# Conv tap split between the vector and pool engines, and the schedule of the memory-norm work inside the first attention loop

A Trainium2 kernel in raw Bass, reviewed for correctness before it was run.

## The reference

~~~python
import math
import jax, jax.numpy as jnp
from jax import lax
import numpy as np
import jax
import jax.numpy as jnp
D_MODEL = 1024
BATCH = 1
SEQ = 1024
DEPTH = 1
D_MIX = D_MODEL
HEAD_DIM = 64
N_Q_HEADS = 8
N_KV_HEADS = 2
Q_PER_KV = N_Q_HEADS // N_KV_HEADS
D_ATTN = N_Q_HEADS * HEAD_DIM
D_CONV = D_MIX - D_ATTN
CONV_WIDTH = 31
WINDOW = 128
BLOCK = 128
N_BUCKETS = 32
MAX_EXACT = N_BUCKETS // 2
MAX_DISTANCE = 128
D_FF = int(math.ceil(8 * D_MODEL / 3 / 256) * 256)
EPS = 1e-6
D_Q = N_Q_HEADS * HEAD_DIM
D_KV = N_KV_HEADS * HEAD_DIM
D_IN = D_Q + 2 * D_KV + 2 * D_CONV
def rms_norm(x, g):
    xf = x.astype(jnp.float32)
    y = xf * lax.rsqrt(jnp.mean(xf * xf, axis=-1, keepdims=True) + EPS)
    return (y * g.astype(jnp.float32)).astype(x.dtype)
def layer_norm(x, g, b):
    xf = x.astype(jnp.float32)
    mu = jnp.mean(xf, axis=-1, keepdims=True)
    var = jnp.mean(jnp.square(xf - mu), axis=-1, keepdims=True)
    y = (xf - mu) * lax.rsqrt(var + EPS)
    return (y * g.astype(jnp.float32) + b.astype(jnp.float32)).astype(x.dtype)
def t5_causal_bucket(dist):
    is_small = dist < MAX_EXACT
    d = jnp.maximum(dist, 1).astype(jnp.float32)
    large = MAX_EXACT + (jnp.log(d / MAX_EXACT) / math.log(MAX_DISTANCE / MAX_EXACT)
                         * (N_BUCKETS - MAX_EXACT)).astype(jnp.int32)
    large = jnp.minimum(large, N_BUCKETS - 1)
    return jnp.where(is_small, dist, large)
def conformer_conv(u, conv_dw, conv_dw_b, conv_ln_g, conv_ln_b, w_conv_pw):
    a, gate = jnp.split(u, 2, axis=-1)
    h = a * jax.nn.sigmoid(gate)
    h = lax.conv_general_dilated(
        h, conv_dw[:, None, :].astype(h.dtype), window_strides=(1,),
        padding=[(CONV_WIDTH - 1, 0)],
        dimension_numbers=("NWC", "WIO", "NWC"),
        feature_group_count=D_CONV) + conv_dw_b
    h = jax.nn.silu(layer_norm(h, conv_ln_g, conv_ln_b))
    return h @ w_conv_pw
def sliding_window_attention(q, k, v, attn_sinks, rel_bias):
    B, S = q.shape[0], q.shape[1]
    nb = S // BLOCK
    qb = q.reshape(B, nb, BLOCK, N_KV_HEADS, Q_PER_KV, HEAD_DIM)
    pad = ((0, 0), (BLOCK, 0), (0, 0), (0, 0))
    kp, vp = jnp.pad(k, pad), jnp.pad(v, pad)
    def band(t):
        prev = t[:, :S].reshape(B, nb, BLOCK, N_KV_HEADS, HEAD_DIM)
        cur = t[:, BLOCK:].reshape(B, nb, BLOCK, N_KV_HEADS, HEAD_DIM)
        return jnp.concatenate([prev, cur], axis=2)
    kb, vb = band(kp), band(vp)
    scale = 1.0 / math.sqrt(HEAD_DIM)
    s = jnp.einsum("bnqhgd,bnkhd->bnhgqk", qb, kb).astype(jnp.float32) * scale
    qi = jnp.arange(BLOCK)[:, None]
    kj = jnp.arange(2 * BLOCK)[None, :]
    dist = qi + BLOCK - kj
    in_band = (dist >= 0) & (dist < WINDOW)
    bucket = t5_causal_bucket(jnp.maximum(dist, 0))
    bias = rel_bias.astype(jnp.float32)[bucket]
    bias = jnp.transpose(bias, (2, 0, 1)).reshape(N_KV_HEADS, Q_PER_KV, BLOCK, 2 * BLOCK)
    blk = jnp.arange(nb)[:, None, None]
    valid = in_band[None] & ((blk > 0) | (kj[None] >= BLOCK))
    s = jnp.where(valid[None, :, None, None], s + bias, -jnp.inf)
    sink = attn_sinks.astype(jnp.float32).reshape(N_KV_HEADS, Q_PER_KV, 1, 1)
    m = jnp.maximum(jnp.max(s, axis=-1, keepdims=True), sink)
    p = jnp.exp(s - m)
    denom = jnp.sum(p, axis=-1, keepdims=True) + jnp.exp(sink - m)
    p = (p / denom).astype(v.dtype)
    o = jnp.einsum("bnhgqk,bnkhd->bnqhgd", p, vb)
    return o.reshape(B, S, N_Q_HEADS * HEAD_DIM)
def first_inputs(seed: int = 0) -> dict:
    key = jax.random.key(seed)
    ks = jax.random.split(key, 20)
    f = jnp.float32
    nrm = lambda k, shp, sc: jax.random.normal(k, shp, f) * sc
    gain = lambda k, n: 1.0 + 0.05 * jax.random.normal(k, (n,), f)
    return {
        "x": jax.random.normal(ks[0], (BATCH, SEQ, D_MODEL), f),
        "mix_pre_g": gain(ks[1], D_MODEL),
        "mix_post_g": gain(ks[2], D_MODEL),
        "ffn_pre_g": gain(ks[3], D_MODEL),
        "ffn_post_g": gain(ks[4], D_MODEL),
        "w_in": nrm(ks[5], (D_MODEL, D_IN), D_MODEL ** -0.5),
        "conv_dw": nrm(ks[6], (CONV_WIDTH, D_CONV), CONV_WIDTH ** -0.5),
        "conv_dw_b": nrm(ks[7], (D_CONV,), 0.02),
        "conv_ln_g": gain(ks[8], D_CONV),
        "conv_ln_b": nrm(ks[9], (D_CONV,), 0.02),
        "w_conv_pw": nrm(ks[10], (D_CONV, D_CONV), D_CONV ** -0.5),
        "attn_sinks": nrm(ks[11], (N_Q_HEADS,), 0.5),
        "rel_bias": nrm(ks[12], (N_BUCKETS, N_Q_HEADS), 0.5),
        "w_out": nrm(ks[13], (D_MIX, D_MODEL), D_MIX ** -0.5),
        "w_gate": nrm(ks[14], (D_MODEL, D_FF), D_MODEL ** -0.5),
        "w_up": nrm(ks[15], (D_MODEL, D_FF), D_MODEL ** -0.5),
        "w_down": nrm(ks[16], (D_FF, D_MODEL), D_FF ** -0.5),
    }
def first_block(x, mix_pre_g, mix_post_g, ffn_pre_g, ffn_post_g, w_in, conv_dw, conv_dw_b,
              conv_ln_g, conv_ln_b, w_conv_pw, attn_sinks, rel_bias, w_out,
              w_gate, w_up, w_down):
    B, S, _ = x.shape
    h = x
    for _layer in range(DEPTH):
        hn = rms_norm(h, mix_pre_g)
        proj = hn @ w_in
        q = proj[..., :D_Q].reshape(B, S, N_Q_HEADS, HEAD_DIM)
        k = proj[..., D_Q:D_Q + D_KV].reshape(B, S, N_KV_HEADS, HEAD_DIM)
        v = proj[..., D_Q + D_KV:D_Q + 2 * D_KV].reshape(B, S, N_KV_HEADS, HEAD_DIM)
        u = proj[..., D_Q + 2 * D_KV:]
        attn_out = sliding_window_attention(q, k, v, attn_sinks, rel_bias)
        conv_out = conformer_conv(u, conv_dw, conv_dw_b, conv_ln_g, conv_ln_b, w_conv_pw)
        mixed = jnp.concatenate([attn_out, conv_out], axis=-1) @ w_out
        h = h + rms_norm(mixed, mix_post_g)
        hn = rms_norm(h, ffn_pre_g)
        ff = (jax.nn.silu(hn @ w_gate) * (hn @ w_up)) @ w_down
        h = h + rms_norm(ff, ffn_post_g)
    return h
CHUNK = 64
Q_BLOCK = 128
MEM_LEN = 256
MLA_HEADS = 4
MLA_Q_RANK = 256
MLA_KV_RANK = 128
MLA_NOPE = 64
MLA_ROPE = 32
MLA_V = 128
ROPE_THETA = 10000.0
FOX_HEADS = 4
FOX_DIM = 64
CHK_HEADS = 4
CHK_DIM = 64
CHK_LEFT = 8
BAND = (CHK_LEFT + 1) * CHUNK
REL_MAX = 128
REL_SIZE = (CHUNK - 1) + REL_MAX + 1
A_WIDTH = MLA_HEADS * MLA_V
B_WIDTH = FOX_HEADS * FOX_DIM
C_WIDTH = CHK_HEADS * CHK_DIM
MIX_WIDTH = A_WIDTH + B_WIDTH + C_WIDTH
IN_SIZES = (MLA_Q_RANK, MLA_KV_RANK, MLA_ROPE,
            B_WIDTH, B_WIDTH, B_WIDTH, FOX_HEADS,
            C_WIDTH, C_WIDTH, C_WIDTH)
IN_WIDTH = sum(IN_SIZES)
IN_SPLIT_POINTS = tuple(int(v) for v in np.cumsum(IN_SIZES)[:-1])
CROSS_HEADS = 4
CROSS_DIM = 128
CROSS_WIDTH = CROSS_HEADS * CROSS_DIM
FFN_HIDDEN = ((-(-(8 * D_MODEL) // 3) + 255) // 256) * 256
def _rmsnorm(x, g):
    xf = x.astype(jnp.float32)
    y = xf * lax.rsqrt(jnp.mean(xf * xf, axis=-1, keepdims=True) + EPS)
    return (y * g.astype(jnp.float32)).astype(x.dtype)
def _rope_tables(seq):
    pos = jnp.arange(seq, dtype=jnp.float32)
    inv = ROPE_THETA ** (-jnp.arange(0, MLA_ROPE, 2, dtype=jnp.float32) / MLA_ROPE)
    ang = pos[:, None] * inv[None, :]
    return jnp.cos(ang), jnp.sin(ang)
def _rope(x, cos, sin):
    xf = x.astype(jnp.float32)
    x1, x2 = jnp.split(xf, 2, axis=-1)
    return jnp.concatenate([x1 * cos - x2 * sin, x1 * sin + x2 * cos], axis=-1).astype(x.dtype)
def _split_blocks(a, block):
    b, s = a.shape[:2]
    return jnp.moveaxis(a.reshape((b, s // block, block) + a.shape[2:]), 1, 0)
def _merge_blocks(a):
    nb, b, blk = a.shape[:3]
    return jnp.moveaxis(a, 0, 1).reshape(b, nb * blk, -1)
def _mla(c_q, c_kv, k_rope, q_norm, w_uq, kv_norm, w_ukv, cos, sin):
    b, s, _ = c_q.shape
    q = (_rmsnorm(c_q, q_norm) @ w_uq).reshape(b, s, MLA_HEADS, MLA_NOPE + MLA_ROPE)
    q_nope, q_pe = jnp.split(q, [MLA_NOPE], axis=-1)
    q = jnp.concatenate([q_nope, _rope(q_pe, cos[:, None], sin[:, None])], axis=-1)
    kv = (_rmsnorm(c_kv, kv_norm) @ w_ukv).reshape(b, s, MLA_HEADS, MLA_NOPE + MLA_V)
    k_nope, v = jnp.split(kv, [MLA_NOPE], axis=-1)
    k_pe = _rope(k_rope, cos, sin)
    k = jnp.concatenate(
        [k_nope, jnp.broadcast_to(k_pe[:, :, None, :], (b, s, MLA_HEADS, MLA_ROPE))], axis=-1)
    scale = (MLA_NOPE + MLA_ROPE) ** -0.5
    k_chunk = jnp.arange(s) // CHUNK
    def attend(args):
        qb, idx = args
        q_chunk = (idx * Q_BLOCK + jnp.arange(Q_BLOCK)) // CHUNK
        sc = jnp.einsum('bqhd,bkhd->bhqk', qb, k, preferred_element_type=jnp.float32) * scale
        sc = jnp.where(k_chunk[None, :] <= q_chunk[:, None], sc, -jnp.inf)
        p = jax.nn.softmax(sc, axis=-1).astype(v.dtype)
        return jnp.einsum('bhqk,bkhd->bqhd', p, v)
    out = lax.map(attend, (_split_blocks(q, Q_BLOCK), jnp.arange(s // Q_BLOCK)))
    return _merge_blocks(out)
def _fox(q, k, v, f_logit, f_bias):
    b, s, _ = q.shape
    q = q.reshape(b, s, FOX_HEADS, FOX_DIM)
    k = k.reshape(b, s, FOX_HEADS, FOX_DIM)
    v = v.reshape(b, s, FOX_HEADS, FOX_DIM)
    log_f = jax.nn.log_sigmoid(f_logit.astype(jnp.float32) + f_bias.astype(jnp.float32))
    cum = jnp.cumsum(log_f, axis=1)
    cum_k = jnp.transpose(cum, (0, 2, 1))
    scale = FOX_DIM ** -0.5
    k_pos = jnp.arange(s)
    def attend(args):
        qb, cq, idx = args
        q_pos = idx * Q_BLOCK + jnp.arange(Q_BLOCK)
        sc = jnp.einsum('bqhd,bkhd->bhqk', qb, k, preferred_element_type=jnp.float32) * scale
        sc = sc + jnp.transpose(cq, (0, 2, 1))[..., None] - cum_k[:, :, None, :]
        sc = jnp.where(k_pos[None, :] <= q_pos[:, None], sc, -jnp.inf)
        p = jax.nn.softmax(sc, axis=-1).astype(v.dtype)
        return jnp.einsum('bhqk,bkhd->bqhd', p, v)
    out = lax.map(attend, (_split_blocks(q, Q_BLOCK), _split_blocks(cum, Q_BLOCK),
                           jnp.arange(s // Q_BLOCK)))
    return _merge_blocks(out)
def _chunk_rel(q, k, v, rel_table):
    b, s, _ = q.shape
    q = q.reshape(b, s, CHK_HEADS, CHK_DIM)
    k = k.reshape(b, s, CHK_HEADS, CHK_DIM)
    v = v.reshape(b, s, CHK_HEADS, CHK_DIM)
    pad = CHK_LEFT * CHUNK
    kp = jnp.pad(k, ((0, 0), (pad, 0), (0, 0), (0, 0)))
    vp = jnp.pad(v, ((0, 0), (pad, 0), (0, 0), (0, 0)))
    qi = jnp.arange(CHUNK)
    ki = jnp.arange(BAND)
    rel = qi[:, None] + pad - ki[None, :]
    rel_idx = jnp.clip(rel, -(CHUNK - 1), REL_MAX) + (CHUNK - 1)
    bias = rel_table[:, rel_idx].astype(jnp.float32)
    scale = CHK_DIM ** -0.5
    def attend(args):
        qc, idx = args
        start = idx * CHUNK
        kb = lax.dynamic_slice_in_dim(kp, start, BAND, axis=1)
        vb = lax.dynamic_slice_in_dim(vp, start, BAND, axis=1)
        valid = (start - pad + ki) >= 0
        sc = jnp.einsum('bqhd,bkhd->bhqk', qc, kb, preferred_element_type=jnp.float32) * scale
        sc = jnp.where(valid, sc + bias[None], -jnp.inf)
        p = jax.nn.softmax(sc, axis=-1).astype(vb.dtype)
        return jnp.einsum('bhqk,bkhd->bqhd', p, vb)
    out = lax.map(attend, (_split_blocks(q, CHUNK), jnp.arange(s // CHUNK)))
    return _merge_blocks(out)
def _cross(h, m, w_cq, w_ckv, w_co):
    b, s, _ = h.shape
    n = m.shape[1]
    q = (h @ w_cq).reshape(b, s, CROSS_HEADS, CROSS_DIM)
    k, v = jnp.split(m @ w_ckv, 2, axis=-1)
    k = k.reshape(b, n, CROSS_HEADS, CROSS_DIM)
    v = v.reshape(b, n, CROSS_HEADS, CROSS_DIM)
    sc = jnp.einsum('bshd,bmhd->bhsm', q, k, preferred_element_type=jnp.float32) * (CROSS_DIM ** -0.5)
    p = jax.nn.softmax(sc, axis=-1).astype(v.dtype)
    o = jnp.einsum('bhsm,bmhd->bshd', p, v).reshape(b, s, CROSS_WIDTH)
    return o @ w_co
def second_inputs(seed: int = 0) -> dict:
    key = jax.random.key(seed)
    ks = jax.random.split(key, 24)
    def nrm(k, shape, fan_in):
        return jax.random.normal(k, shape, jnp.float32) * (fan_in ** -0.5)
    def gain(k, shape):
        return 1.0 + 0.05 * jax.random.normal(k, shape, jnp.float32)
    L = DEPTH
    return {
        'x': jax.random.normal(ks[0], (BATCH, SEQ, D_MODEL), jnp.float32),
        'mem': jax.random.normal(ks[1], (BATCH, MEM_LEN, D_MODEL), jnp.float32),
        'norm_mix': gain(ks[2], (L, D_MODEL)),
        'w_in': nrm(ks[3], (L, D_MODEL, IN_WIDTH), D_MODEL),
        'q_norm': gain(ks[4], (L, MLA_Q_RANK)),
        'w_uq': nrm(ks[5], (L, MLA_Q_RANK, MLA_HEADS * (MLA_NOPE + MLA_ROPE)), MLA_Q_RANK),
        'kv_norm': gain(ks[6], (L, MLA_KV_RANK)),
        'w_ukv': nrm(ks[7], (L, MLA_KV_RANK, MLA_HEADS * (MLA_NOPE + MLA_V)), MLA_KV_RANK),
        'f_bias': jax.random.uniform(ks[8], (L, FOX_HEADS), jnp.float32, minval=1.0, maxval=4.0),
        'rel_bias': 0.3 * jax.random.normal(ks[9], (L, CHK_HEADS, REL_SIZE), jnp.float32),
        'out_norm': gain(ks[10], (L, MIX_WIDTH)),
        'w_o': nrm(ks[11], (L, MIX_WIDTH, D_MODEL), MIX_WIDTH),
        'norm_cross': gain(ks[12], (L, D_MODEL)),
        'norm_mem': gain(ks[13], (L, D_MODEL)),
        'w_cq': nrm(ks[14], (L, D_MODEL, CROSS_WIDTH), D_MODEL),
        'w_ckv': nrm(ks[15], (L, D_MODEL, 2 * CROSS_WIDTH), D_MODEL),
        'w_co': nrm(ks[16], (L, CROSS_WIDTH, D_MODEL), CROSS_WIDTH),
        'norm_ffn': gain(ks[17], (L, D_MODEL)),
        'w_gu': nrm(ks[18], (L, D_MODEL, 2 * FFN_HIDDEN), D_MODEL),
        'w_down': nrm(ks[19], (L, FFN_HIDDEN, D_MODEL), FFN_HIDDEN),
        'final_norm': gain(ks[20], (D_MODEL,)),
    }
def second_block(x, mem, norm_mix, w_in, q_norm, w_uq, kv_norm, w_ukv, f_bias, rel_bias,
              out_norm, w_o, norm_cross, norm_mem, w_cq, w_ckv, w_co, norm_ffn, w_gu,
              w_down, final_norm):
    s = x.shape[1]
    cos, sin = _rope_tables(s)
    for l in range(DEPTH):
        h = _rmsnorm(x, norm_mix[l])
        proj = h @ w_in[l]
        (c_q, c_kv, k_rope, fq, fk, fv, f_logit, cq, ck, cv) = jnp.split(
            proj, IN_SPLIT_POINTS, axis=-1)
        ya = _mla(c_q, c_kv, k_rope, q_norm[l], w_uq[l], kv_norm[l], w_ukv[l], cos, sin)
        yb = _fox(fq, fk, fv, f_logit, f_bias[l])
        yc = _chunk_rel(cq, ck, cv, rel_bias[l])
        ga, gb, gc = jnp.split(out_norm[l], [A_WIDTH, A_WIDTH + B_WIDTH])
        y = jnp.concatenate([_rmsnorm(ya, ga), _rmsnorm(yb, gb), _rmsnorm(yc, gc)], axis=-1)
        x = x + y @ w_o[l]
        x = x + _cross(_rmsnorm(x, norm_cross[l]), _rmsnorm(mem, norm_mem[l]),
                       w_cq[l], w_ckv[l], w_co[l])
        h = _rmsnorm(x, norm_ffn[l])
        gate, up = jnp.split(h @ w_gu[l], 2, axis=-1)
        x = x + (jax.nn.silu(gate) * up) @ w_down[l]
    return _rmsnorm(x, final_norm)
def setup_inputs(seed=0):
    out = dict(first_inputs(seed))
    for name, value in second_inputs(seed + 1).items():
        if name != "x":
            out[name + "_2"] = value
    return out
def reference(
    x, mix_pre_g, mix_post_g, ffn_pre_g, ffn_post_g, w_in, conv_dw, conv_dw_b, conv_ln_g,
    conv_ln_b, w_conv_pw, attn_sinks, rel_bias, w_out, w_gate, w_up, w_down, mem_2, norm_mix_2,
    w_in_2, q_norm_2, w_uq_2, kv_norm_2, w_ukv_2, f_bias_2, rel_bias_2, out_norm_2, w_o_2,
    norm_cross_2, norm_mem_2, w_cq_2, w_ckv_2, w_co_2, norm_ffn_2, w_gu_2, w_down_2,
    final_norm_2,
):
    x = first_block(
        x, mix_pre_g, mix_post_g, ffn_pre_g, ffn_post_g, w_in, conv_dw, conv_dw_b, conv_ln_g,
        conv_ln_b, w_conv_pw, attn_sinks, rel_bias, w_out, w_gate, w_up, w_down,
    )
    return second_block(
        x, mem_2, norm_mix_2, w_in_2, q_norm_2, w_uq_2, kv_norm_2, w_ukv_2, f_bias_2,
        rel_bias_2, out_norm_2, w_o_2, norm_cross_2, norm_mem_2, w_cq_2, w_ckv_2, w_co_2,
        norm_ffn_2, w_gu_2, w_down_2, final_norm_2,
    )
_drawn_inputs = setup_inputs
def setup_inputs(seed=0):
    import zlib
    import numpy as np
    out = dict(_drawn_inputs(seed))
    spreads = {}
    factors = {'attn_sinks': 8.0,
     'q_norm_2': 6.653,
     'norm_cross_2': 8.0,
     'norm_mem_2': 8.0,
     'norm_ffn_2': 2.757}
    for name, (base, spread) in spreads.items():
        noise = np.random.default_rng([zlib.crc32(name.encode()), seed]).standard_normal(out[name].shape)
        drawn = base * np.exp(spread * noise) if base else spread * noise
        out[name] = jnp.asarray(drawn.astype(out[name].dtype))
    for name, factor in factors.items():
        out[name] = (out[name] * factor).astype(out[name].dtype)
    return out
~~~

## The kernel before

This version passed the check below.

Parts that the change does not touch are left out, as marked.

~~~python
import math
from contextlib import ExitStack
import numpy as np
import concourse.bass as bass
from concourse import mybir
F32 = mybir.dt.float32
F32R = mybir.dt.float32r
ACT = mybir.ActivationFunctionType
ALU = mybir.AluOpType
AX = mybir.AxisListType
S = 1024
D = 1024
NT = 8
FF = 2816
NF = FF // 128
EPS = 1e-6
NEG = -1e30
TAPS = 31
KB = 1024
class Queue:
    def __init__(self, sem):
        self.sem, self.items, self.count, self.met, self.own = sem, [], 0, {}, 0
# ... lines 23 to 100 left out
def build(nc, ctx, I, out_dram):
    BASE = 16512
    RING = 5
# ... lines 104 to 109 left out
    BIG = off["big"]
# ... lines 111 to 114 left out
    def sem(name):
        return ctx.enter_context(nc.semaphore(name))
    PE, AC, DV, PL, SP = (Queue(sem("s_" + n)) for n in ("pe", "act", "dve", "pool", "sp"))
    def mark():
        return PE.last() + AC.last() + DV.last() + PL.last()
    P = ctx.enter_context(nc.psum_tensor("P", [128, 8, 512], F32))
    PF = P[:, :, :].rearrange("p b n -> p (b n)")
# ... lines 122 to 128 left out
    WH = [sb(f"wh{i}", [128, 1024], off["wh"] + 4 * KB * i, F32R) for i in range(RING)]
    WL = [sb(f"wl{i}", [128, 1024], off["wl"] + 4 * KB * i, F32R) for i in range(RING)]
    AH = sb("ah", [128, 8, 1024], off["ah"], F32R)
    AL = sb("al", [128, 8, 1024], off["al"], F32R)
# ... lines 133 to 163 left out
    h1 = nc.dram_tensor("h1", (S, D), F32, kind="Internal").ap()
    h2 = nc.dram_tensor("h2", (S, D), F32, kind="Internal").ap()
    h3 = nc.dram_tensor("h3", (S, D), F32, kind="Internal").ap()
    h4 = nc.dram_tensor("h4", (S, D), F32, kind="Internal").ap()
    kv_dram = nc.dram_tensor("kv_dram", (2, 128, 1024), F32, kind="Internal").ap()
    sk1 = nc.dram_tensor("sk1", (8, 128 * 384), F32, kind="Internal")
    sk2 = nc.dram_tensor("sk2", (4, 128 * 768), F32, kind="Internal")
# ... lines 171 to 202 left out
    RT = D ** -0.5
# ... lines 204 to 371 left out
    GB = [big(f"gb{i}", [128, 1024], 72 + 4 * i) for i in range(2)]
    XR = [Place(big(f"xr{i}", [128, 1024], 80 + 4 * i)) for i in range(2)]
    HT = [Place(big(f"ht{i}", [128, 1024], 4 * i)) for i in range(2)]
    XN = [Place(big(f"xn{i}", [128, 1024], at)) for i, at in enumerate((8, 12, 56, 60))]
    class Passage:
# ... lines 377 to 393 left out
        def keep(self, t, b, tok, *waits):
            if self.g_post is None:
                t_m = cp(M0[t][:, :], b.ap, tok, self.after, *waits)
            else:
                s, v = col(), col()
                t_s = act(M0[t][:, :], b.ap, ACT.Square, tok, self.after, *waits, scale=RT, accum_out=s)
                t_m = tt(M0[t][:, :], b.ap, GB[0][:, 0:512], ALU.mult, t_s, self.t_gb[0])
                self.ss0[t] = (v, ts(v, s, EPS, None, ALU.add, None, t_s))
            b.free = [t_m]
            self.m0[t] = t_m
        def a(self, t, b, tok):
# ... lines 405 to 410 left out
            below = self.t_h[t - 1] if t in (2, 3) else None
            t_s = act(j.ap[:, 0:512], b.ap, ACT.Square, tok, j.free, below, scale=RT, accum_out=s)
            self.t_a = t_s
            self.r1[t] = inv_rms(s, v0, t_s, t_v0)
        def b(self, t, b, tok):
            H, X = HT[t % 2], XR[t % 2]
# ... lines 417 to 430 left out
        def squares(self, t):
            H, s = HT[t % 2], col()
            t_s = act(XN[t % 4].ap[:, :], H.ap[:, :], ACT.Square, self.t_h[t], XN[t % 4].free, scale=RT, accum_out=s)
            H.free = [t_s]
            if self.h is not None:
                H.free.append(l_h[t % 2].start(AC, self.h[128 * t:128 * t + 128, :], H.ap[:, :], self.t_h[t]))
            self.r2[t] = inv_rms(s, epsc[:, 0:1], t_s)
        def c(self, t):
            r, t_r = self.r2[t]
            X, H = XN[t % 4], HT[t % 2]
# ... lines 441 to 448 left out
    def token_stage(order, slot, col_tok, passage, extra=None, keep_waits=()):
# ... lines 450 to 509 left out
        if not passage.final:
            for t in range(5, NT):
                pending.append(lambda t=t: passage.d(t))
    def softmax_rows(src, dst, n, nm, t_nm, waits=(), scale=1.0):
        rs = col()
        return rs, act(dst, src, ACT.Exp, t_nm, *waits, bias=nm, accum_out=rs)
    SGT = [sb(f"sg{i}", [128, 512], off["sg"] + 2 * KB * i) for i in range(2)]
    SGR = Ring([Place(t) for t in SGT])
# ... lines 518 to 533 left out
    stat0 = {}
    def square0(t):
        X, N = x0[t % 6], n0[t % 4]
        s = col()
        t_s = act(N.ap[:, :], X.ap[:, :], ACT.Square, t_x0[t], N.free, scale=RT, accum_out=s)
        stat0[t] = inv_rms(s, epsc[:, 0:1], t_s)
    def norm0(t):
        X, N = x0[t % 6], n0[t % 4]
        r, t_r = stat0[t]
        t_n = stt(N.ap[:, :], X.ap[:, :], r, GB[1][:, :], ALU.mult, ALU.mult, t_r, t_g0)
        X.free = [t_n]
        load0(t + 6)
        return t_n
    load0(0)
    t_g0 = l_gb[1].start(SP, GB[1][:, :], I["mix_pre_g"].partition_broadcast(128))
    for t in range(1, 4):
        load0(t)
    load_chunk()
    load_chunk()
    for t in range(4, 6):
        load0(t)
    l_misc.start(SP, cw[0:31, :], I["conv_dw"])
    for i, name in enumerate(("conv_dw_b", "conv_ln_g", "conv_ln_b")):
        l_misc.start(SP, cw[31 + i:32 + i, :], I[name].rearrange("(a n) -> a n", a=1))
    l_misc.start(SP, oh1[:, :], I["c_oh1"])
    l_misc.start(SP, rb1[0:32, :], I["rel_bias"])
    l_misc.start(SP, oh2a[:, :], I["c_oh2"][0:128, :])
    l_misc.start(SP, oh2b[:, :], I["c_oh2"][128:192, :])
    rel2 = I["rel_bias_2"][0]
    l_misc.start(SP, rb2a[:, :], rel2[:, 0:128].rearrange("h r -> r h"), allow_slow_non_contiguous=True)
    l_misc.start(SP, rb2b[:, :], rel2[:, 128:192].rearrange("h r -> r h"), allow_slow_non_contiguous=True)
    t_misc = l_misc.start(SP, sinks[:, :], I["attn_sinks"].partition_broadcast(128))
    t_n0 = {}
    for t in range(3):
        square0(t)
    t_n0[0] = norm0(0)
    for t in range(4):
        if t + 1 < 4:
            t_n0[t + 1] = norm0(t + 1)
        n0[t].free = [turn_in(n0[t].ap, 8, t, 0, t_n0[t])]
        if t == 0:
            square0(3)
        if t in (0, 2):
            send_chunk()
    square0(4)
    square0(5)
    for t in range(4, NT):
        t_n0[t] = norm0(t)
        if t < 6:
            square0(t + 2)
    def turn0(t):
        n0[t % 4].free = [turn_in(n0[t % 4].ap, 8, t, 0, t_n0[t])]
    for t in range(4, NT):
        pending.append(lambda t=t: turn0(t))
    def bias_tables():
        b, g = take_bank(), SGR.take()
        t_m = mm(b.ap[0:8, 0:383], rb1[0:33, :], oh1[:, :], True, True, t_misc, ones_row, b.free, inc=True)
        t_c = cp(g.ap[0:8, 0:383], b.ap[0:8, 0:383], t_m, g.free)
        b.free = [t_c]
        g.free = [l_sk[0].start(SP, bass.AP(sk1, 0, [[128 * 384, 8], [384, 128], [1, 383]]),
                               g.ap[0:8, 0:383].unsqueeze(1).to_broadcast([8, 128, 383]), t_c)]
        for i, (a, n) in enumerate(((0, 512), (512, 255))):
            b, g = take_bank(), SGR.take()
            mm(b.ap[0:4, 0:n], rb2a[:, :], oh2a[:, a:a + n], True, False, t_misc, b.free)
            t_m = mm(b.ap[0:4, 0:n], rb2b[:, :], oh2b[:, a:a + n], False, True, inc=True)
            t_c = cp(g.ap[0:4, 0:n], b.ap[0:4, 0:n], t_m, g.free)
            b.free = [t_c]
            g.free = [l_sk[1 + i].start(SP, bass.AP(sk2, a, [[128 * 768, 4], [768, 128], [1, n]]),
                                   g.ap[0:4, 0:n].unsqueeze(1).to_broadcast([4, 128, n]), t_c)]
    q1 = big("q1", [128, 4, 1024], 0)
    kp1 = big("kp1", [128, 4, 1024], 16)
    v1 = big("v1", [128, 8, 128], 32)
    hp = big("hp", [128, 4, 1054], 36)
    acc = big("acc", [128, 4, 1024], 52.5)
    b1 = big("b1", [128, 8, 256], 68.5)
    s1 = [Place(big(f"s1_{i}", [128, 2, 256], 76.5 + 2 * i)) for i in range(3)]
    v1t = big("v1t", [128, 1024], 76.5)
    pt1 = [Place(big(f"pt1_{i}", [128, 4, 128], 82.5 + 2 * i)) for i in range(2)]
    o1s = [Place(t) for t in SGT]
    cwt = big("cwt", [128, 4, 34], 86.5)
    b = take_bank()
    for c in range(4):
        t_m = tr(b.ap[:, 34 * c:34 * c + 34], cw[0:34, 128 * c:128 * c + 128], t_misc, b.free, inc=(c == 3))
    t_cw = cp(cwt[:, :, :], b.ap[:, 0:136].rearrange("p (c w) -> p c w", c=4), t_m, x0[5].free)
    b.free = [t_cw]
    first = []
    t_hp0 = DV.put(lambda e: e.memset(hp[:, :, 0:30], 0.0))
    t_nsink = ts(nsink[:, :], sinks[:, :], -1.0, None, ALU.mult, None, t_misc)
    taps = []
    tap_last = {}
    POOL_TAPS = 8
    def tap_steps(c, t_h):
        state = [None]
        def step(w):
            def go():
                src = hp[:, c, w:w + 1024]
                if w == 0:
                    state[0] = ts(acc[:, c, :], src, cwt[:, c, 0:1], cwt[:, c, 31:32], ALU.mult, ALU.add,
                                  t_h, t_cw, t_hp0, first)
                else:
                    state[0] = stt(acc[:, c, :], src, cwt[:, c, w:w + 1], acc[:, c, :], ALU.mult, ALU.add, state[0])
                tap_last[c] = state[0]
            return go
        more = [step(w) for w in range(TAPS - POOL_TAPS if c == 3 else TAPS)]
        mixed = []
        while taps or more:
            mixed += taps[0:1] + more[0:1]
            del taps[0:1], more[0:1]
        taps.extend(mixed)
    def some_taps(n):
        for _ in range(min(n, len(taps))):
            taps.pop(0)()
    prod = Ring([Place(big(f"prod{i}", [128, 512], 80.5 + 2 * i)) for i in range(3)])
    ptaps = []
    p_acc = [None, None]
    def pool_taps(t_h):
        def step(w, hf):
            def go():
                src, dst = hp[:, 0, w + 512 * hf:w + 512 * hf + 512], acc[:, 0, 512 * hf:512 * hf + 512]
                if w == 0:
                    p_acc[hf] = act(dst, src, ACT.Identity, t_h, t_cw, t_hp0, first, scale=cwt[:, 0, 0:1],
                                    bias=cwt[:, 0, 31:32])
                    return
                g = prod.take()
                t_p = act(g.ap[:, :], src, ACT.Copy, g.free, first, scale=cwt[:, 0, w:w + 1])
                p_acc[hf] = PL.put(lambda e: e.tensor_tensor(dst, dst, g.ap[:, :], ALU.add), t_p, p_acc[hf])
                g.free = [p_acc[hf]]
            return go
        ptaps.extend(step(w, hf) for w in range(TAPS) for hf in range(2))
    def spare(n=4):
        some_taps(n)
        for _ in range(min(3, len(ptaps))):
            ptaps.pop(0)()
    for c in range(4):
        sg = {}
        def gate(th, b, tok):
            g = SGR.take()
            sg[th] = (g, act(g.ap[:, :], b.ap, ACT.Sigmoid, tok, g.free))
            return [sg[th][1]]
        t_hc = []
        def glu(th, b, tok):
            g, t_g = sg[th]
            t = tt(hp[:, c, 30 + 512 * th:542 + 512 * th], b.ap, g.ap[:, :], ALU.mult, tok, t_g)
            g.free = [t]
            t_hc.append(t)
            return [t]
        feature_group([gate, glu], spare)
        if c == 0:
            bias_tables()
            t_skew = flatten([l.last() for l in l_sk])
            first += mark() + l_xr[0].last() + l_xr[1].last() + t_skew
            t_b1 = l_bias.start(SP, b1[:, :, :], bass.AP(sk1, 127, [[383, 128], [128 * 384, 8], [1, 256]]), first)
            pool_taps(t_hc)
        else:
            tap_steps(c, t_hc)
    t_kz = []
    for g in range(2):
        for s_ in range(2):
            z = 64 * (1 - s_)
            t_kz.append(DV.put(lambda e, i=2 * g + s_, z=z: e.memset(kp1[z:z + 64, i, :], 0.0), first))
    t_k1 = []
    def k_out(th, b, tok):
        cs = slice(512 * th, 512 * th + 512)
        t = []
        for g in range(2):
            for s_ in range(2):
                o, i = kp1[64 * s_:64 * s_ + 64, 2 * g + s_, cs], b.ap[64 * g:64 * g + 64, :]
                t.append(act(o, i, ACT.Copy, tok, first))
        t_k1.extend(t)
        return t
    feature_group([k_out], spare)
    t_vt = []
    def v_out(th, b, tok):
        t = act(v1t[:, 512 * th:512 * th + 512], b.ap, ACT.Copy, tok, first)
        t_vt.append(t)
        return [t]
    feature_group([v_out], spare)
    t_v1 = []
    def v_turn():
        for g in range(2):
            b = take_bank()
# ... lines 715 to 722 left out
    def q_out(m):
        def go(th, b, tok):
            t = act(q1[:, m, 512 * th:512 * th + 512], b.ap, ACT.Copy, tok, first, scale=0.125)
            t_q1[m] = t
            return [t]
# ... lines 728 to 735 left out
    def attention(steps, scores, soft, turn, values):
        n = len(steps)
        for i in range(n + 3):
# ... lines 739 to 748 left out
            some_taps(1)
            for due, fn in list(later):
                if due <= i:
                    later.remove((due, fn))
                    fn()
        while later:
            later.pop(0)[1]()
    later = []
    sc_banks = banks[0:3]
    tr_banks = Ring(banks[3:5])
# ... lines 759 to 765 left out
    def sc1(i):
        n, g = steps1[i]
        W = 128 if n == 0 else 256
# ... lines 769 to 776 left out
    def so1(i):
# ... lines 778 to 783 left out
        for j in range(2):
            h = 2 * g + j
            t_x = DV.put(lambda e, j=j, h=h: e.tensor_tensor_reduce(
                out=s.ap[:, j, 0:W], in0=b.ap[:, 256 * j:256 * j + W], in1=b1[:, h, 256 - W:256], scale=1.0,
                scalar=NEG, op0=ALU.add, op1=ALU.max, accum_out=mx[:, j:j + 1]), d["sc"], t_b1, s.free)
        b.free = [t_x]
        t_n = stt(nm, mx, -1.0, nsink[:, 2 * g:2 * g + 2], ALU.mult, ALU.min, t_x, t_nsink)
        t_d = tt(es, nm, sinks[:, 2 * g:2 * g + 2], ALU.add, t_n)
        for j in range(2):
            t_e = act(s.ap[:, j, 0:W], s.ap[:, j, 0:W], ACT.Exp, t_n, bias=nm[:, j:j + 1],
                      accum_out=rows[n]["rs"][:, 2 * g + j:2 * g + j + 1])
        rows[n]["t"].append(act(rows[n]["es"][:, 2 * g:2 * g + 2], es, ACT.Exp, t_d))
        d["p"] = t_e
# ... lines 797 to 803 left out
                t_m = tr(b.ap[:, 128 * (nb * j + kb):128 * (nb * j + kb) + 128], s.ap[:, j, 128 * kb:128 * kb + 128],
                         d["p"], b.free, inc=(j == 1 and kb == nb - 1))
        s.free = [t_m]
        o, v = pt.ap[:, 0:2 * nb, :], b.ap[:, 0:256 * nb].rearrange("p (k c) -> p k c", c=128)
        t_c = cp(o, v, t_m, pt.free) if i % 3 == 0 else act(o, v, ACT.Copy, t_m, pt.free)
        b.free = [t_c]
        d["pt"] = t_c
    def va1(i):
        n, g = steps1[i]
        d = st[i]
        W, pt, ob = d["W"], pt1[i % 2], o_banks[n % 2]
        nb, kv = W // 128, g // 2
        for j in range(2):
            for kb in range(nb):
                h = 2 * g + j
                t_m = mm(ob.ap[:, 64 * h:64 * h + 64], pt.ap[:, nb * j + kb, :],
                         v1[:, n + 1 - nb + kb, 64 * kv:64 * kv + 64], kb == 0, kb == nb - 1,
                         d["pt"], t_v1, ob.free if g == 0 else None, inc=(j == 1 and kb == nb - 1))
        pt.free = [t_m]
        if g == 3:
            r = rows[n]
            den, rden, o1 = col(8), col(8), o1s[n % 2]
            t_d = tt(den, r["rs"], r["es"], ALU.add, r["t"], AC.last())
            t_r = DV.put(lambda e: e.reciprocal(rden, den), t_d)
            t_o = tt(o1.ap[:, :].rearrange("p (h d) -> p h d", h=8), ob.ap.rearrange("p (h d) -> p h d", h=8),
                     rden.unsqueeze(2).to_broadcast([128, 8, 64]), ALU.mult, t_r, t_m, o1.free)
            ob.free = [t_o]
            def turn_y():
                bank_turn[0] = 7
                col_ready[n] = []
                o1.free = [turn_in(o1.ap, 4, n, 0, t_o)]
            later.append((i + 6, turn_y))
    def last_q():
        bank_turn[0] = 5
        feature_group([q_out(3)], lambda: some_taps(2))
    later.append((0, last_q))
    later.append((0, lambda: mem_load()))
    pool_acc = [sb(f"pool_acc{i}", [128, 512], off["ah"] + (4 * i + 2) * KB) for i in range(2)]
    pool_prod = Ring([Place(sb(f"pool_prod{i}", [128, 512], off["al"] + (4 * i + 2) * KB)) for i in range(2)])
    t_pa = [None, None]
    def pool_tap(w, hf):
        src, o, k = hp[:, 3, w + 512 * hf:w + 512 * hf + 512], pool_acc[hf], cwt[:, 3, w:w + 1]
        if w == TAPS - POOL_TAPS:
            t_pa[hf] = PL.put(lambda e: e.tensor_scalar(o[:, :], src, k, None, ALU.mult), t_hc, t_cw, t_hp0, swa0)
            return
        g = pool_prod.take()
        t_p = PL.put(lambda e: e.tensor_scalar(g.ap[:, :], src, k, None, ALU.mult), g.free, swa0)
        t_pa[hf] = PL.put(lambda e: e.tensor_tensor(o[:, :], o[:, :], g.ap[:, :], ALU.add), t_p, t_pa[hf])
        g.free = [t_pa[hf]]
    def pool_sum():
        some_taps(len(taps))
        for hf in range(2):
            cs = slice(512 * hf, 512 * hf + 512)
            tap_last[3 + hf] = tt(acc[:, 3, cs], acc[:, 3, cs], pool_acc[hf][:, :], ALU.add, t_pa[hf], tap_last[3])
        for t in range(4, NT):
            col_free[t] = col_free[t] + [tap_last[3], tap_last[4]]
    for x in range(2 * POOL_TAPS):
        later.append((1 + x, lambda x=x: pool_tap(TAPS - POOL_TAPS + x // 2, x % 2)))
    later.append((2 * POOL_TAPS + 1, pool_sum))
    yc1 = [Place(big(f"yc1_{i}", [128, 512], 36 + 2 * i)) for i in range(NT)]
    t_y = {}
    def conv_turn(tb):
        some_taps(len(taps))
        b, y = banks[7], yc1[tb].ap
        for c in range(4):
            t_m = tr(b.ap[:, 128 * c:128 * c + 128], acc[:, c, 128 * tb:128 * tb + 128], conv_done(), b.free, inc=(c == 3))
        t_c = act(y[:, :], b.ap, ACT.Copy, t_m, conv_done())
        b.free = [t_c]
        def stat():
            bs, mv = col(6), col(2)
            t_b = DV.put(lambda e: e.bn_stats(bs, y[:, :]), t_c)
            t_a = DV.put(lambda e: e.bn_aggr(mv, bs), t_b)
            r, t_r = inv_rms(mv[:, 1:2], epsc[:, 0:1], t_a)
            def norm():
                t_y[tb] = ts(y[:, :], y[:, :], mv[:, 0:1], r, ALU.subtract, ALU.mult, t_r)
            later.append((21 + tb + tb // 2, norm))
        later.append((19 + tb + tb // 2, stat))
    def conv_done():
        if "t" not in t_y:
            t_y["t"] = list(tap_last.values()) + flatten(p_acc)
        return t_y["t"]
    for tb in range(NT):
        later.append((18 + tb + tb // 2, lambda tb=tb: conv_turn(tb)))
    MH = sb("mh", [128, 8, 256], off["ah"] + 16 * KB, F32R)
    ML = sb("ml", [128, 8, 256], off["al"] + 16 * KB, F32R)
    mem_sq = sb("mem_sq", [128, 1024], off["ah"] + 16 * KB)
    memx = [sb(f"memx{i}", [128, 1024], off["ah"] + (24 + 4 * i) * KB) for i in range(2)]
    gmem = sb("gmem", [128, 1024], off["al"] + 24 * KB)
    xk_out = sb("xk_out", [128, 4, 256], off["al"] + 28 * KB)
    xv_out = sb("xv_out", [128, 2, 512], off["ah"] + 24 * KB)
    swa0, t_mem = [], []
    def mem_load():
        swa0.extend(mark())
        for i in range(2):
            l_mem.start(SP, memx[i][:, :], I["mem_2"][0][128 * i:128 * i + 128, :], swa0)
        t_mem.append(l_mem.start(SP, gmem[:, :], I["norm_mem_2"][0].partition_broadcast(128), swa0))
    t_mn, t_mh, t_xkv, r_mem = {}, [], [], {}
    def mem_square(i):
        s = col()
        t_s = act(mem_sq[:, :], memx[i][:, :], ACT.Square, t_mem, swa0, r_mem[0][1] if i else None, scale=RT, accum_out=s)
        r_mem[i] = inv_rms(s, epsc[:, 0:1], t_s)
    def mem_norm(i):
        r, t_r = r_mem[i]
        t_mn[i] = stt(memx[i][:, :], memx[i][:, :], r, gmem[:, :], ALU.mult, ALU.mult, t_r)
    def mem_turn(i, g):
        b = banks[7]
        for j in range(4):
            kk = 4 * g + j
            t_m = tr(b.ap[:, 128 * j:128 * j + 128], memx[i][:, 128 * kk:128 * kk + 128], t_mn[i], b.free, inc=(j == 3))
        t_mh.extend(split_in(b, 4, MH[:, 4 * g:4 * g + 4, 128 * i:128 * i + 128],
                             ML[:, 4 * g:4 * g + 4, 128 * i:128 * i + 128], t_m, r_mem[1][1], swa0))
    def mem_key(m):
        k, b = next_chunk(), banks[7]
        for i in range(8):
            tok = mm3(b.ap[:, 0:256], k.hi[:, 128 * i:128 * i + 128], k.lo[:, 128 * i:128 * i + 128], MH[:, i, :],
                      ML[:, i, :], i == 0, i == 7, k.ready, b.free, t_mh, inc=(i == 7))
        t0 = act(xk_out[:, m, :], b.ap[:, 0:256], ACT.Copy, tok, swa0)
        b.free = [t0]
        t_xkv.append(t0)
        chunk_done(k, tok)
    vks = []
    def mem_value(t):
        if t == 0:
            vks.extend(next_chunk() for _ in range(4))
        b = banks[7]
        for i in range(8):
            k, ii = vks[i // 2], i % 2
            tok = mm3(b.ap, MH[:, i, 128 * t:128 * t + 128], ML[:, i, 128 * t:128 * t + 128],
                      k.hi[:, 512 * ii:512 * ii + 512], k.lo[:, 512 * ii:512 * ii + 512], i == 0, i == 7,
                      k.ready, b.free, t_mh, inc=(i == 7))
        t0 = act(xv_out[:, t, :], b.ap, ACT.Copy, tok, list(t_mn.values()))
        b.free = [t0]
        t_xkv.append(t0)
        if t == 1:
            chunks_done(vks, tok)
            l_kv.start(SP, kv_dram[0], xk_out[:, :, :].rearrange("p a b -> p (a b)"), t_xkv)
            l_kv.start(SP, kv_dram[1], xv_out[:, :, :].rearrange("p a b -> p (a b)"), t_xkv)
    for i in range(2):
        later.append((7 + i, lambda i=i: mem_square(i)))
        later.append((10 + i, lambda i=i: mem_norm(i)))
        for g in range(2):
            later.append((13 + 2 * i + g, lambda i=i, g=g: mem_turn(i, g)))
        later.append((25 + 3 * i, lambda i=i: mem_value(i)))
    for m in range(4):
        later.append((18 + m + m // 2, lambda m=m: mem_key(m)))
    attention(steps1, sc1, so1, tu1, va1)
    bank_turn[0] = 0
    for i in range(2):
        SGR.places[i].free = o1s[i].free
    done1 = mark() + l_kv.last()
    ZH = big("zh", [128, 4, 1024], 0, F32R)
    ZL = big("zl", [128, 4, 1024], 16, F32R)
    t_z = {}
    def ln_back(th, t_y):
        for c in range(4):
            b, g = take_bank(), SGR.take()
            for j in range(4):
                t_m = tr(b.ap[:, 128 * j:128 * j + 128], yc1[4 * th + j].ap[:, 128 * c:128 * c + 128], t_y, b.free,
                         inc=(j == 3))
            t_s = act(g.ap[:, :], b.ap, ACT.Silu, t_m, g.free, bias=cwt[:, c, 33:34], scale=cwt[:, c, 32:33])
            b.free = [t_s]
            cs = slice(512 * th, 512 * th + 512)
            t_hi = act(ZH[:, c, cs], g.ap[:, :], ACT.Copy, t_s, done1)
            t_lo = tt(ZL[:, c, cs], g.ap[:, :], ZH[:, c, cs].bitcast(F32), ALU.subtract, t_hi)
            g.free = [t_lo]
            t_z[th, c] = [t_hi, t_lo]
    ln_back(0, [t_y[tb] for tb in range(4)])
    pws = [next_chunk() for _ in range(4)]
    for th in range(2):
        for m, k in enumerate(pws):
            v = lambda i: (k.hi[:, 128 * i:128 * i + 128], k.lo[:, 128 * i:128 * i + 128])
            b = take_bank()
            cs = slice(512 * th, 512 * th + 512)
            tok = feature_unit(k, v, 4, lambda i: (ZH[:, i, cs], ZL[:, i, cs]), th, b, [t_z[th, c] for c in range(4)])
            hi, lo = AH[:, 4 + m, cs], AL[:, 4 + m, cs]
            t_hi = act(hi, b.ap, ACT.Copy, tok, done1)
            t_lo = tt(lo, b.ap, hi.bitcast(F32), ALU.subtract, t_hi, done1)
            b.free = [t_lo]
            for t in range(4 * th, 4 * th + 4):
                col_ready[t] = col_ready[t] + [t_hi, t_lo]
            if th == 0 and m == 0:
                ln_back(1, [t_y[tb] for tb in range(4, 8)])
            if th == 1:
                chunk_done(k, tok)
    pas = Passage(I["x"], I["mix_post_g"], I["ffn_pre_g"], h1, after=mark())
    eight = [list(range(8))] * 2
    token_stage(eight, lambda j, p: p, lambda j, p, t: col_ready[t], pas)
    ff_big = big("ff", [128, NF, 1024], 0)
    def ffn(x, g_post, g_pre, h, final=False):
        nonlocal pas
        t_ff = {}
        held = {}
        first_in = mark() + l_h[0].last() + l_h[1].last()
        class Split:
            free = {}
            made = {}
            done = 0
            early = {}
            def __call__(self, j, p):
                at = p if j == 0 else 14 + p
                goal = min(at + 5, NF if j == 0 else NF + 14)
                while self.done < goal:
                    self.one(self.done)
                    self.done += 1
                    if self.done == NF:
                        later_pas.begin()
            def part(self, f, s, a, b, w):
                t_hi = act(AH[:, s, a:b], ff_big[:, f, a:b], ACT.Copy, t_ff[f], w)
                t_lo = tt(AL[:, s, a:b], ff_big[:, f, a:b], AH[:, s, a:b].bitcast(F32), ALU.subtract, t_hi, w)
                return [t_hi, t_lo]
            def begin(self):
                for f in range(2):
                    self.early[f] = self.part(f, f, 0, 512, col_free[0])
            def one(self, at):
                f, s = at % NF, at % 8
                if at in self.early:
                    self.made[at] = [self.early[at], self.part(f, s, 512, 1024, col_free[4])]
                else:
                    self.made[at] = [self.part(f, s, 0, 1024, self.free.get(s, col_free[0] + col_free[4]))] * 2
            def used(self, j, p, tok):
                at = p if j == 0 else 14 + p
                self.free[at % 8] = [tok]
        split = Split()
        def pair_of(m):
            sg = {}
            def gate(th, b, tok):
                g = SGR.take()
                sg[th] = (g, act(g.ap[:, :], b.ap, ACT.Silu, tok, g.free))
                if m == NF - 1 and th == 1:
                    split.begin()
                return [sg[th][1]]
            def up(th, b, tok):
                g, t_g = sg[th]
                if "mark" not in held and th:
                    held["mark"] = mark() + l_h[0].last() + l_h[1].last()
# ... lines 1039 to 1102 left out
    CH = big("ch", [128, 3, 1024], 32, F32R)
    CL = big("cl", [128, 3, 1024], 44, F32R)
# ... lines 1105 to 1107 left out
    def cq_out(m):
        def go(th, b, tok):
# ... lines 1110 to 1112 left out
            for s_ in range(2):
                t_hi = act(hi[s_], b.ap[64 * s_:64 * s_ + 64, :], ACT.Copy, tok, in0, scale=0.125)
            for s_ in range(2):
                t.append(stt(cqs[64 * (1 - s_):64 * (1 - s_) + 64, 2 * m + s_, cs], b.ap[64 * s_:64 * s_ + 64, :], 0.125,
# ... lines 1117 to 1120 left out
    def ck_out(m):
# ... lines 1122 to 1133 left out
        return go
    def pair_out(dst, m, toks, scale, waits):
        def go(th, b, tok):
            t = []
            for s_ in range(2):
                t.append(act(dst[64 * s_:64 * s_ + 64, 2 * m + s_, 512 * th:512 * th + 512],
                             b.ap[64 * s_:64 * s_ + 64, :], ACT.Copy, tok, waits, scale=scale))
            toks.extend(t)
            return t
# ... lines 1143 to 1172 left out
    def heads_attention(kind, q, k, v, nh, dv, width, p_ring, pt_ring, o_ring, finish, t_q, t_k, t_v, began):
# ... lines 1174 to 1177 left out
        def sc(x):
            i, h = steps[x]
            a, b = width(i)
            W = b - a
# ... lines 1182 to 1192 left out
        def so(x):
# ... lines 1194 to 1201 left out
            if kind == "chunk":
                mx = col()
                dst2, bias = dst, b2[:, h, 640 - W:640]
                if W > 512:
                    dst2, bias = (v_.rearrange("p (a n) -> p a n", a=2) for v_ in (dst, bias))
                t_x = DV.put(lambda e: e.tensor_tensor_reduce(out=dst2, in0=ap, in1=bias, scale=1.0,
                                                              scalar=NEG, op0=ALU.add, op1=ALU.max, accum_out=mx),
                             d["t"], t_b2m, pr.free)
                banks[p[0]].free = banks[p[1]].free = [t_x]
# ... lines 1211 to 1219 left out
            rs = rows[i][:, h:h + 1]
            d["p"] = act(dst, src, ACT.Exp, t_n, pr.free, bias=nm, accum_out=rs)
            if kind != "chunk":
                banks[p[0]].free = banks[p[1]].free = [d["p"]]
# ... lines 1224 to 1261 left out
    def group_norm(o, n, junk, t_o, *waits):
        s = col()
        return inv_rms(s, epsc[:, 0:1], act(junk, o, ACT.Square, t_o, *waits, scale=n ** -0.5, accum_out=s))
    in2 = mark()
    t_yc = {}
    def chunk_finish(i, o, t_o, x):
        r, t_r = group_norm(o.ap[:, :], 256, yc[:, i, :], t_o, in2)
        def norm():
            t_yc[i] = stt(yc[:, i, :], o.ap[:, :], r, gout[:, 768:1024], ALU.mult, ALU.mult, t_r, t_gout)
            o.free = [t_yc[i]]
        later.append((x + 4, norm))
    heads_attention("chunk", lambda h, i: cqs[:, h, 128 * i:128 * i + 128],
                    lambda h, a, b: [ck1[:, h, a:b], ck2[:, h, a:b]],
# ... lines 1275 to 1292 left out
    def narrow_out(t, b, tok):
        T = tt_ring[t % 2]
# ... lines 1295 to 1297 left out
        v = col(2)
        t_s = act(T.ap[:, 0:256], b.ap[:, 0:256], ACT.Square, tok, w, accum_out=sq[:, 0:1])
        t_s2 = act(T.ap[:, 256:384], b.ap[:, 256:384], ACT.Square, tok, w, accum_out=sq[:, 1:2])
        t_a = ts(v[:, 0:1], sq[:, 0:1], 1.0 / 256, EPS, ALU.mult, ALU.add, t_s)
        t_b = ts(v[:, 1:2], sq[:, 1:2], 1.0 / 128, EPS, ALU.mult, ALU.add, t_s2)
        r, t_r = inv_sqrt(v, t_a, t_b)
# ... lines 1304 to 1343 left out
    t2 = stt(z1[:, :], fl[:, :], -1.0, fl[:, :], ALU.mult, ALU.max, t1, in4)
    t3 = act(z1[:, :], z1[:, :], ACT.Exp, t2, scale=-1.0)
    t4 = act(z1[:, :], z1[:, :], ACT.Ln, t3, bias=1.0)
    t5 = stt(fl[:, :], fl[:, :], 0.0, z1[:, :], ALU.min, ALU.subtract, t4)
# ... lines 1348 to 1362 left out
    for t in range(NT):
        later.append((2 + 4 * t, lambda t=t: turn_yc(t)))
    p3 = [Place(sb(f"p3_{i}", [128, 1024], off["ah"] + 4 * KB * i)) for i in range(3)]
    pt3 = [Place(sb(f"pt3_{i}", [128, 8, 128], off["al"] + 4 * KB * i)) for i in range(2)]
    o3 = [Place(big(f"o3_{i}", [128, 256], 58 + i)) for i in range(2)]
    SQ = [Place(big(f"sq3_{i}", [128, 256], 56 + i)) for i in range(2)]
# ... lines 1369 to 1371 left out
    def fox_finish(i, o, t_o, x):
# ... lines 1373 to 1375 left out
        def norm():
            t_y = stt(o.ap[:, :], o.ap[:, :], r, gout[:, 512:768], ALU.mult, ALU.mult, t_r, t_gout)
            def turn_y():
                o.free = [turn_in(o.ap, 2, i, 4, t_y, ring=Ring([banks[6 + i % 2]]))]
            later.append((x + 5, turn_y))
        later.append((x + 4, norm))
    heads_attention("fox", lambda h, i: fqp[:, h, 128 * i:128 * i + 128], lambda h, a, b: [fkp[:, h, a:b]],
                    lambda h, kb: fv[:, kb, 64 * h:64 * h + 64], 4, 64, lambda i: (0, 128 * i + 128),
# ... lines 1384 to 1395 left out
    MS = 96 ** -0.5
# ... lines 1397 to 1399 left out
    for h in range(4):
        for th in range(2):
            b = take_bank()
            cs = slice(512 * th, 512 * th + 512)
            tok = feature_unit(k, lambda i: (k.hi[:, 512 * i + 128 * h:512 * i + 128 * h + 128],
                                             k.lo[:, 512 * i + 128 * h:512 * i + 128 * h + 128]), 2,
                               lambda i: (CH[:, i, cs], CL[:, i, cs]), th, b, lat_t)
            t0 = act(mq[0:64, h, cs], b.ap[0:64, :], ACT.Copy, tok, in6, scale=MS)
            t1 = stt(mq[64:96, h, cs], b.ap[64:96, :], MS, ropeq[64:96, cs], ALU.mult, ALU.mult, tok, t0, t_rq, in6)
            g = rtmp[th]
# ... lines 1410 to 1445 left out
    def mla_finish(i, o, t_o, x):
# ... lines 1447 to 1449 left out
        def norm():
            t_y = stt(o.ap[:, :], o.ap[:, :], r, gout[:, 0:512], ALU.mult, ALU.mult, t_r, t_gout)
            def turn_y():
                o.free = [turn_in(o.ap, 4, i, 0, t_y, ring=Ring([banks[6 + i % 2]]))]
            later.append((x + 5, turn_y))
        later.append((x + 4, norm))
    heads_attention("mla", lambda h, i: mq[:, h, 128 * i:128 * i + 128], lambda h, a, b: [mk[:, h, a:b]],
                    lambda h, kb: mv_[:, kb, 128 * h:128 * h + 128], 4, 128, lambda i: (0, 128 * i + 128),
# ... lines 1458 to 1467 left out
    def xq_out(m):
        def go(th, b, tok):
            t_xq.append(act(xq[:, m, 512 * th:512 * th + 512], b.ap, ACT.Copy, tok, in8, scale=128 ** -0.5))
            return [t_xq[-1]]
        return go
# ... lines 1473 to 1480 left out
    def cross_finish(i, o, t_o, x):
        def turn_y():
            col_ready[i] = []
            o.free = [turn_in(o.ap, 4, i, 0, t_o, ring=Ring([banks[6 + i % 2]]))]
        later.append((x + 4, turn_y))
    heads_attention("cross", lambda h, i: xq[:, h, 128 * i:128 * i + 128], lambda h, a, b: [xk[:, h, a:b]],
                    lambda h, kb: xv[:, kb, 128 * h:128 * h + 128], 4, 128, lambda i: (0, 256),
# ... lines 1488 to 1515 left out
_INS = ["x", "mix_pre_g", "mix_post_g", "ffn_pre_g", "ffn_post_g", "w_in", "conv_dw", "conv_dw_b", "conv_ln_g",
# ... lines 1517 to 1520 left out
def kernel(**inputs):
# ... lines 1522 to 1530 left out
    for name, a in given.items():
        arrays[f"in_{name}_dram"] = a
        args[name] = nc.dram_tensor(f"in_{name}_dram", a.shape, _mybir.dt.from_np(a.dtype), kind="ExternalInput").ap()
    out = nc.dram_tensor("out_0_dram", (1024, 1024), _mybir.dt.float32, kind="ExternalOutput").ap()
# ... lines 1535 to 1538 left out
~~~

## The change

The depthwise convolution's last channel group is split between the vector engine and the pool engine. The pool share drops from eight taps to six, so the pool sum joins the vector result earlier in the first attention loop. The second memory-row square now waits only for the first square, which last wrote the shared scratch, and not for the whole inverse-RMS chain. The memory norm, transposes and key projections move one or two steps later, so their inputs are ready when the in-order engines reach them.

~~~diff
--- before.py
+++ after.py
@@ -620,9 +620,9 @@
     t_hp0 = DV.put(lambda e: e.memset(hp[:, :, 0:30], 0.0))
     t_nsink = ts(nsink[:, :], sinks[:, :], -1.0, None, ALU.mult, None, t_misc)
     taps = []
     tap_last = {}
-    POOL_TAPS = 8
+    POOL_TAPS = 6
     def tap_steps(c, t_h):
         state = [None]
         def step(w):
             def go():
@@ -890,18 +890,19 @@
     memx = [sb(f"memx{i}", [128, 1024], off["ah"] + (24 + 4 * i) * KB) for i in range(2)]
     gmem = sb("gmem", [128, 1024], off["al"] + 24 * KB)
     xk_out = sb("xk_out", [128, 4, 256], off["al"] + 28 * KB)
     xv_out = sb("xv_out", [128, 2, 512], off["ah"] + 24 * KB)
-    swa0, t_mem = [], []
+    swa0, t_mem, t_msq = [], [], []
     def mem_load():
         swa0.extend(mark())
         for i in range(2):
             l_mem.start(SP, memx[i][:, :], I["mem_2"][0][128 * i:128 * i + 128, :], swa0)
         t_mem.append(l_mem.start(SP, gmem[:, :], I["norm_mem_2"][0].partition_broadcast(128), swa0))
     t_mn, t_mh, t_xkv, r_mem = {}, [], [], {}
     def mem_square(i):
         s = col()
-        t_s = act(mem_sq[:, :], memx[i][:, :], ACT.Square, t_mem, swa0, r_mem[0][1] if i else None, scale=RT, accum_out=s)
+        t_s = act(mem_sq[:, :], memx[i][:, :], ACT.Square, t_mem, swa0, t_msq, scale=RT, accum_out=s)
+        t_msq[:] = [t_s]
         r_mem[i] = inv_rms(s, epsc[:, 0:1], t_s)
     def mem_norm(i):
         r, t_r = r_mem[i]
         t_mn[i] = stt(memx[i][:, :], memx[i][:, :], r, gmem[:, :], ALU.mult, ALU.mult, t_r)
@@ -939,14 +940,14 @@
             l_kv.start(SP, kv_dram[0], xk_out[:, :, :].rearrange("p a b -> p (a b)"), t_xkv)
             l_kv.start(SP, kv_dram[1], xv_out[:, :, :].rearrange("p a b -> p (a b)"), t_xkv)
     for i in range(2):
         later.append((7 + i, lambda i=i: mem_square(i)))
-        later.append((10 + i, lambda i=i: mem_norm(i)))
+        later.append((12 + i, lambda i=i: mem_norm(i)))
         for g in range(2):
-            later.append((13 + 2 * i + g, lambda i=i, g=g: mem_turn(i, g)))
+            later.append((14 + 2 * i + g, lambda i=i, g=g: mem_turn(i, g)))
         later.append((25 + 3 * i, lambda i=i: mem_value(i)))
     for m in range(4):
-        later.append((18 + m + m // 2, lambda m=m: mem_key(m)))
+        later.append((19 + m + m // 2, lambda m=m: mem_key(m)))
     attention(steps1, sc1, so1, tu1, va1)
     bank_turn[0] = 0
     for i in range(2):
         SGR.places[i].free = o1s[i].free
~~~

## The check

The check is the build for the chip, then a run in the instruction-level simulator with its race detector on. The run must end, and the outputs must be finite and agree with the reference within bounds. The ways it can end:

A. it passes
B. a data race: two accesses to the same memory (SBUF, PSUM or DRAM) that nothing orders, a PSUM bank conflict among them
C. a semaphore race: a wait that different increments can meet, or an increment or clear that is not ordered with a wait and can change what the wait sees
D. deadlock or hang: instructions wait on each other for ever, whether the build finds the cycle, the simulator stops, or the run times out
E. NaN or inf turns up in an output or on the way
F. wrong values: finite, but they differ from the reference by more than the check allows
G. a read of memory that was never written or still holds another tile's data, or an access out of bounds
H. the build refuses the kernel: no space, an operand or instruction that the hardware rules do not allow, or a check of the builder such as low-precision accumulation
I. the chip stops the program with an error

## The review, before the run

**Tap coverage.** `tap_steps` for c == 3 builds `range(TAPS - POOL_TAPS)`, now w = 0..24. The pool loop runs x = 0..11, and `TAPS - POOL_TAPS + x // 2` gives w = 25..30 for both halves. Together they cover 31 taps with none repeated. The initialising branch `w == TAPS - POOL_TAPS` is hit at x = 0 and x = 1, so each `pool_acc` half is written before it is added to. The bias enters once, at w == 0 on the vector engine. Only the summation order changes.

**pool_sum, now at step 13.** The last pool taps are due at steps 11 and 12, so both `t_pa` entries are final. `some_taps(len(taps))` flushes the vector taps first, so `tap_last[3]` is the w = 24 token. Each add waits for `t_pa[hf], tap_last[3]`. The flush is earlier, which costs time at most.

**pool_acc and pool_prod over AH/AL.** They sit at byte offsets 2–4 KB and 6–8 KB, which are columns 512..1023 of blocks 0 and 1.
- Earlier readers are covered by `swa0`. `mem_load` fills it at step 0, after `last_q`, and the first pool tap is at step 1.
- Later writers are `turn_y` for n ≥ 4. The first is at step 4·4+3+6 = 25, long after `pool_sum` extends `col_free[t]` at step 13.
- `turn_y` for n = 0..3 writes columns 0..511, which are disjoint.

**hp overwritten by yc1.** `conv_turn` first runs at step 18 and caches `conv_done()`. By then `tap_last` holds keys 1 to 4. Keys 3 and 4 follow the `t_pa` chain, and each link waits for its product `t_p`, so every pool read of `hp` is ordered before the ACT copy. The Trainium skill's "GPSIMD Engine Reference" warns that consecutive Pool instructions do not synchronise the cores. The explicit `t_p, t_pa[hf]` waits remain.

**mem_sq, the place that deserves the least trust.** A wait was loosened here. Two ACT squares write the same 4 KB at `ah`+16 KB.
- The first call sees an empty `t_msq`. The second, at step 8, sees the token stored by `t_msq[:] = [t_s]`, so the two writes are ordered.
- Nobody reads `mem_sq`, so the old wait on `r_mem[0][1]` protected nothing more that is visible. Each square takes its own `col()` for `accum_out`.
- `MH` overlays this scratch. `mem_turn` still passes `r_mem[1][1]`, which follows square 1, which now follows square 0 directly. Both writes precede the first `MH` write.

**Moved steps.**
- Squares run at 7 and 8, norms at 12 and 13, and transposes at 14, 15, 16 and 17. `t_mn[i]` and `r_mem[1]` exist when used.
- `t_mh` is complete at 17. Keys run at 19, 20, 22 and 23, and values at 25 and 28, so `next_chunk()` is called in the same order: four key chunks, then four value chunks.
- The loop runs 35 steps if `steps1` holds the 8×4 pairs, and the final `while later` drains leftovers.

**Bank 7.** It is shared by `mem_turn`, `turn_y`, `conv_turn`, `mem_key` and `mem_value`. New coincidences are `turn_y` with `mem_turn(1,1)` at 17, and `conv_turn` with a key at 19 and 22. `conv_turn`, `mem_key` and `mem_value` visibly wait for `b.free` and replace it after evacuation. `mem_turn` visibly waits for `b.free` too and leaves its replacement to `split_in`, and `turn_y` leaves both to `turn_in`; these two helpers are not shown but are unchanged and passed before. No two engines meet on the bank unordered.

**memx and xv_out.** `xv_out` covers `memx[0]`. Its write follows matmuls that wait for `t_mh`, hence follow the transposes, and also waits for `t_mn`. This is safe.

**Deadlock and semaphores.** Waits use tokens of instructions already emitted, and the queues are in order, so moving emissions adds no cycle. No DMA, semaphore or count was added.

**Uninitialised reads, shapes, dtypes.** None changed.

What remains is the hidden helpers, whose contracts are used as before.

A 0.94, B 0.03, C 0.005, D 0.005, E 0.002, F 0.008, G 0.005, H 0.004, I 0.001.

Forecast: A.

## The result

The version passed the check.

## Which parts matter

Each of these was run through the same check:

- the change without its part at lines 624 to 624 (from `POOL_TAPS = 8`) of the kernel before: passed the check
- the change without its part at lines 903 to 903 (from `t_s = act(mem_sq[:, :], memx[i][:, :], ACT.Square, t_mem, swa0, r_mem[`) of the kernel before: passed the check

## Why

The version passed, so the question is what keeps each moved or loosened piece in order. No run above fails, so every slip named below is marked not run.

**The loosened wait on `mem_sq`.** Both squares write one scratch at `off["ah"] + 16 * KB`. The second used to wait for `r_mem[0][1]`, the end of the first row's inverse-RMS chain. It now waits for `t_msq`, which `t_msq[:] = [t_s]` sets to the first square itself. Nothing reads the scratch, and each call has its own `s = col()` for `accum_out`. So write after write is the only hazard inside the pair, and the narrower token covers it. Dropping the wait altogether would have left no explicit wait between the two writes, only the order of the ACT queue and whatever other waits imply (not run).

**`MH` over the same bytes.** `mem_turn` passes `r_mem[1][1], swa0` to `split_in`. `r_mem[1]` follows square 1, and square 1 follows square 0, so the first `MH` write comes after both scratch writes. Had `mem_turn` waited for `r_mem[0][1]` instead, that wait would not have covered square 1, and only queue order or other waits could have kept square 1 ahead of the `MH` write (not run).

**The tap split.** Both ranges come from the one constant. The vector engine takes `range(TAPS - POOL_TAPS if c == 3 else TAPS)`, which is w = 0 to 24. The pool starts at `TAPS - POOL_TAPS` and takes w = 25 to 30 for both halves over x = 0 to 11. `pool_sum` is due at `2 * POOL_TAPS + 1`, which is 13, and the first `conv_turn` is due at 18.

That last distance is the real limit on the constant. Eight taps put the sum at 17, still before 18. Nine would put it at 19. `conv_turn` would then cache `conv_done()` without the final adds and transpose `acc` with no wait for the pool's share (not run).

**The pool scratch in AH and AL.** It covers columns 512 to 1023 of blocks 0 and 1. The first `turn_y` to write there is for n = 4, due at 25. `col_free[t]` has held both sum tokens since step 13.

**The moved memory work.**

| Work | Steps |
|---|---|
| squares | 7, 8 |
| norms | 12, 13 |
| transposes | 14 to 17 |
| keys | 19, 20, 22, 23 |
| values | 25, 28 |

Each stage is emitted after the tokens it names exist. `t_mh` is complete at 17, before the first key reads it. A key moved to step 16 would have waited for a `t_mh` that lacked the last transpose (not run). The four key chunks are still taken before the four value chunks. A value step before the last key would have swapped weights (not run).

**Bank 7.** `conv_turn`, `mem_key` and `mem_value` pass `b.free` to their first writes and replace it with the evacuation token. As far as the bank is concerned, the order of these three may therefore change. `mem_turn` and `turn_y` also pass through `split_in` and `turn_in`, whose bodies are left out above.

**What the runs decide.** The change passes without its part at line 624, so with eight pool taps and the other edits. It also passes without its part at line 903, so with the old wait. Neither part is needed for correctness, and neither breaks it.

The rescheduled steps were not taken out on their own. The evidence does not settle whether any of the edits saves time.

## On a chip

The pass says nothing of speed: the Trainium skill's "SBUF — State Buffer" states that a vector instruction with two SBUF inputs and a pool instruction that reads SBUF lock each other out, so the gain from moving two taps back to the vector engine has to be measured. Nothing shown reports a run of this kernel on a chip.

## The review in hindsight

The forecast was right. The step that decided it was following `mem_sq` through its overlay: "Nobody reads `mem_sq`, so the old wait on `r_mem[0][1]` protected nothing more that is visible", and then checking that `r_mem[1][1]` in `mem_turn` still reaches back to both squares. The run without the part at line 903 passed too, which agrees that the two waits are interchangeable here.

Two small flaws remain. The review calls "`conv_turn` with a key at 19 and 22" a new coincidence on bank 7. With the old due steps, keys ran at 18, 19, 21 and 22, and `conv_turn` ran at 18, 19, 21 and 22 as well. The change cuts four meetings to two, and only the meeting of `turn_y` with `mem_turn(1,1)` at 17 is new. The `b.free` argument holds either way.

The review also placed `pool_sum` at 13 and `conv_turn` at 18 without stating the bound that links them, namely that `2 * POOL_TAPS + 1` must stay below 18.

## What to carry to other kernels

When a wait on the end of a chain is replaced by a wait on its first instruction, list every access to the shared bytes, overlays included, and check that each later user still reaches all earlier writers, and each later writer all earlier readers, through some token. When work is moved among numbered steps, write out the old and the new step of every producer and consumer and compare them. When a constant sets both a split of work and a due step, check the coverage of the split and the distance to the first consumer.
